# A change to a kernel

A Trainium2 kernel in raw Bass. Each change is traced through the code before it is run; then its result is given, and at the end why.

## The inputs

From the reference program:

~~~python
D_MODEL = 1024
BATCH = 1
SEQ = 1024
DEPTH = 1
GRID_W = 64
CTX_LEN = 256
N_MOD = 6
DIFF_HEADS = 4
DIFF_DH = 64
DIFF_VD = 2 * DIFF_DH
ATTN_WIDTH = DIFF_HEADS * DIFF_VD
HY_WIDTH = D_MODEL - ATTN_WIDTH
HY_ORDER = 2
HY_DIRS = 2
HY_EMB_DIM = 33
HY_BANDS = (HY_EMB_DIM - 1) // 2
HY_FILTER_ORDER = 64
HY_DECAY_TARGET = 1e-2
HY_FAST_DECAY_PCT = 0.3
HY_SLOW_DECAY_PCT = 1.5
Q_COLS = DIFF_HEADS * 2 * DIFF_DH
K_COLS = Q_COLS
V_COLS = ATTN_WIDTH
HY_COLS = (HY_ORDER + 1) * HY_WIDTH
IN_COLS = Q_COLS + K_COLS + V_COLS + HY_COLS
MIX_WIDTH = ATTN_WIDTH + HY_WIDTH
D_FF = 2816
SHORT_CONV = 3
ROPE_BASE = 10000.0
QBLOCK = 128
EPS = 1e-6
F32 = jnp.float32
CHUNK = 64
LEFT_CHUNKS = 8
HEAD_DIM = 64
N_HEADS_A = 8
N_HEADS_B = 8
WIDTH_A = N_HEADS_A * HEAD_DIM
WIDTH_B = N_HEADS_B * HEAD_DIM
MAX_REL = 128
N_REL = 2 * MAX_REL + 1
QUERY_BLOCK = 128
CONV_WIDTH = 3
IN_WIDTH = 3 * WIDTH_A + 3 * WIDTH_B + 2 * D_MODEL
_drawn_inputs = setup_inputs
def setup_inputs(seed=0):
    out = dict(first_inputs(seed))
    for name, value in second_inputs(seed + 1).items():
        if name != "x":
            out[name + "_2"] = value
    return out
def setup_inputs(seed=0):
    import zlib
    import numpy as np
    out = dict(_drawn_inputs(seed))
    spreads = {}
    factors = {'b_mod': 3.11,
     'norm_mix': 8.0,
     'norm_ffn': 8.0,
     'lam_q1': 8.0,
     'lam_k1': 8.0,
     'lam_q2': 5.138,
     'lam_k2': 22.221,
     'subln': 8.0,
     'hy_conv_b': 5.324,
     'hy_freq': 8.0,
     'hy_norm': 8.0,
     'ffn_conv_b': 8.0,
     'norm1_g_2': 5.795,
     'q_norm_g_2': 8.0,
     'k_norm_g_2': 8.0,
     'rel_bias_2': 6.343,
     'norm2_g_2': 3.804,
     'ffn_conv_b_2': 7.855}
    for name, (base, spread) in spreads.items():
        noise = np.random.default_rng([zlib.crc32(name.encode()), seed]).standard_normal(out[name].shape)
        drawn = base * np.exp(spread * noise) if base else spread * noise
        out[name] = __import__('jax').numpy.asarray(drawn.astype(out[name].dtype))
    for name, factor in factors.items():
        out[name] = (out[name] * factor).astype(out[name].dtype)
    return out
~~~

## The kernel

This version passes the check below. Parts that the changes do not touch are left out, as marked.

~~~python
from contextlib import ExitStack
import math
import numpy as np
import concourse.bass as bass
from concourse import mybir
F32 = mybir.dt.float32
F32R = mybir.dt.float32r
ALU = mybir.AluOpType
ACT = mybir.ActivationFunctionType
AX = mybir.AxisListType
DFF = 2816
NF = DFF // 128
# ... lines 13 to 81 left out
    def mark(self, *key):
        self.count += self.by
        assert self.final or key not in self.value, key
        assert not self.final or self.value[key] == self.count, key
        self.value[key] = self.count
        return self.sem, self.by
    def at(self, *key):
        assert not self.final or key in self.value, key
        return self.sem, self.value.get(key, self.by)
# ... lines 91 to 94 left out
class Dry:
    def then_inc(self, *a):
        return self
# ... lines 98 to 104 stand in the diff
    def wait_ge(self, sem, value):
        if self.seen.get(id(sem), 0) < value:
            self.seen[id(sem)] = value
            self.x.wait_ge(sem, value)
# ... lines 109 to 115 left out
        self.activation = x.activation
class Vector(Engine):
    def __init__(self, x):
# ... lines 119 to 125 stand in the diff
        self.tensor_tensor, self.memset, self.affine_select, self.dma_start = x.tensor_tensor, x.memset, x.affine_select, x.dma_start
class Sync(Engine):
    def __init__(self, x):
# ... lines 129 to 179 left out
def load_weights(k, e, upto):
    while k.next_load < min(upto + 1, len(k.sched)):
# ... lines 182 to 187 left out
        if b is not None:
# ... lines 189 to 191 left out
            elif before == "unit":
                e.wait_ge(*k.low.at(b, None))
            elif before == "first":
                e.wait_ge(*sums_of(k, b + 1).at(b + 1, "s4"))
                if (b + 1, "m2") in k.pieces.index:
                    e.wait_ge(*k.low.at(b + 1, "m2"))
            elif before in DOWN_KINDS:
# ... lines 199 to 201 left out
                else:
                    e.wait_ge(*k.low.at(b, down_parts(k.sched[b][1], before)[-1]))
            else:
                e.wait_ge(*k.low.at(b, "m4"))
# ... lines 206 to 225 left out
def pair_sums(k, e, j):
    signal = sums_of(k, j)
    a, b, SX = k.RAW[:, k.slot[j - 1], :], k.RAW[:, k.slot[j], :], k.SX
    before = j - 2 if k.sched[j - 2][2] in PRODUCTS else None
    e.wait_ge(*k.raw[k.slot[j - 1]].at(j - 1))
    e.wait_ge(*k.raw[k.slot[j]].at(j))
    if before:
        e.wait_ge(*k.low.at(before, "m5"))
# ... lines 234 to 237 left out
    if before:
        e.wait_ge(*k.low.at(before, "m3"))
# ... lines 240 to 266 left out
def split_high(k, e, upto, done=None):
# ... lines 268 to 270 left out
    while k.next_high <= last:
# ... lines 272 to 282 left out
        e.activation(part_slot(k, p)[0], src, ACT.Copy).then_inc(*k.high.mark(j, x))
def split_low(k, e, upto, done=None):
# ... lines 285 to 287 left out
    while k.next_low <= last:
# ... lines 289 to 296 left out
        e.wait_ge(*k.high.at(j, x))
        e.tensor_tensor(lo, part_source(k, j, x)[0], hi.bitcast(F32), ALU.subtract).then_inc(*k.low.mark(j, x))
# ... lines 299 to 312 left out
def take(k, e, name, i):
# ... lines 314 to 320 left out
    e.wait_ge(*(k.in_table[k.pieces.pos[p] // 2 % N_HL].at(j) if k.sched[j][2] == "table" else k.low.at(j, None)))
    return j, *part_slot(k, k.pieces.index[j, None])
def take_part(k, e, j, x):
    e.wait_ge(*k.low.at(j, x))
# ... lines 325 to 329 left out
def blk(i, n=128):
    return slice(i * n, (i + 1) * n)
# ... lines 332 to 342 left out
def pe_start(k, e):
    s, PS, H = k.start, k.PS, k.H
    P = k.pairs_start
    free = {b: [] for b in range(8)}
# ... lines 347 to 349 left out
    e.wait_ge(*s.dve.at("ones"))
    e.wait_ge(*s.dve.at("lam_qk", 1))
    e.matmul(PS[:, 6, 0:2], k.ones[0:64, :], k.lt[:, :], start=True, stop=True).then_inc(*s.pe.mark("lam"))
    free[6] = [s.act.at("lam")]
# ... lines 354 to 363 left out
        free[b] = [s.dve.at("arg", i, 0)]
# ... lines 365 to 374 left out
        free[b] = free[b + 1] = [s.dve.at("hw", o, mt)]
# ... lines 376 to 390 left out
        free[6], free[7] = [s.act.at("mod", o)], [s.dve.at("modc", o)]
# ... lines 392 to 453 left out
    s, PS, H = k.start, k.PS, k.H
# ... lines 455 to 538 left out
def dve_start(k, e):
    s, PS, H = k.start, k.PS, k.H
# ... lines 541 to 552 left out
    lamb = k.lamb
# ... lines 554 to 572 left out
    def low(o, mt):
        e.wait_ge(*s.act.at("hi", o, mt))
        e.tensor_tensor(H[:, 1, mt, :], k.eo[:, mt % 2, :], H[:, 0, mt, :].bitcast(F32), ALU.subtract).then_inc(*s.dve.mark("lo", o, mt))
# ... lines 576 to 587 left out
        e.tensor_tensor(eo[:, 512:1024], hw[:, 0:512], hw[:, 512:1024], ALU.subtract).then_inc(*s.dve.mark("odd", o, mt))
# ... lines 589 to 594 left out
    for o in range(2):
# ... lines 596 to 609 left out
        for i in range(8):
# ... lines 611 to 629 left out
            if i == 3 - o:
                at, bias = blk(o, 8), k.small[:, b0 + 8 * o:b0 + 8 * o + 8]
# ... lines 632 to 664 left out
def sp_start(k, e):
    s, A = k.start, k.A
    e.dma_start(k.small[:, :], A["small"][:, :]).then_inc(*k.in_small.mark(0))
    e.dma_start(k.ident[:, :], A["ident"][:, :]).then_inc(*k.in_small.mark(1))
# ... lines 669 to 682 left out
    for i in range(8):
        e.dma_start(k.X[:, i, :], A["xT"][i]).then_inc(*k.in_x[i].mark(0))
# ... lines 685 to 702 left out
    before = k.slots_qkv[key][1]
# ... lines 704 to 709 left out
def pe_qkv(k, e, free):
    s, PS, H, Hc = k.qkv, k.PS, k.H, k.Hc
# ... lines 712 to 726 left out
    free[6], free[7] = [k.start.act.at("mod", 1)], [k.start.dve.at("modc", 1)]
# ... lines 728 to 755 left out
    free[0], free[1] = [s.dve.at("vc")], [s.act.at("vc")]
    def rope(n, h):
# ... lines 758 to 761 left out
        e.matmul(PS[:, 6, :], k.perm[:, :], k.ev[:, sl, blk(h, 512)], start=True, stop=True).then_inc(*s.pe.mark("rope", n, h))
        free[6] = [s.dve.at("rsin", n, h)]
# ... lines 764 to 777 left out
        free[b] = free[b + 1] = [s.act.at("rope", n)]
# ... lines 779 to 797 left out
        free[b] = free[b + 1] = [s.dve.at("hy", n, 1)]
# ... lines 799 to 802 left out
    free[7] = [s.dve.at("modx")]
    return free
def act_qkv(k, e):
    s, PS, H, Hc = k.qkv, k.PS, k.H, k.Hc
# ... lines 807 to 811 left out
    for i in range(8):
        e.wait_ge(*s.dve.at("c", i))
        e.activation(Hc[:, 0, i, :], k.xc[:, i, :], ACT.Identity, bias=k.modc[:, i:i + 1]).then_inc(*s.act.mark("c_hi", i))
# ... lines 815 to 818 left out
    for i in range(0, 8, 2):
        sl = k.slots_qkv["v", i // 2][0]
        e.activation(k.ev[:, sl, 512:1024], PS[:, i + 1, :], ACT.Copy).then_inc(*s.act.mark("v", i))
    split_high(k, e, units[6])
    e.wait_ge(*s.pe.at("vc", 3))
    e.activation(k.ev[:, k.slots_qkv["vc",][0], 512:1024], PS[:, 1, :], ACT.Copy).then_inc(*s.act.mark("vc"))
    for n in range(8):
# ... lines 826 to 829 left out
        e.activation(k.ev[:, sl, :], k.two(P["qk", n]), ACT.Copy, scale=0.125 if n < 4 else 1.0).then_inc(*s.act.mark("rope", n))
    cb, cw = SOFF["hy_conv_b"], SOFF["hy_conv_w"]
    for n in range(12):
# ... lines 833 to 836 left out
        e.activation(o, k.two(P["hy", n]), ACT.Identity, bias=k.small[:, cb + n:cb + n + 1], scale=k.small[:, cw + 12 + n:cw + 13 + n]).then_inc(*s.act.mark("hy", n))
    split_high(k, e, units[27])
def dve_qkv(k, e):
    s, PS, H, Hc = k.qkv, k.PS, k.H, k.Hc
# ... lines 841 to 860 left out
    for i in range(0, 8, 2):
        sl = k.slots_qkv["v", i // 2][0]
        e.tensor_copy(k.ev[:, sl, 0:512], PS[:, i, :]).then_inc(*s.dve.mark("v", i))
# ... lines 864 to 880 left out
    e.tensor_copy(k.ev[:, k.slots_qkv["vc",][0], 0:512], PS[:, 0, :]).then_inc(*s.dve.mark("vc"))
    def rope(n):
# ... lines 883 to 885 left out
        for h in range(2):
            sl = blk(h, 512)
            e.wait_ge(*s.pe.at("rope", n, h))
            e.tensor_tensor(k.ev[:, a, sl], PS[:, 6, :], k.rope[:, 1, sl], ALU.mult).then_inc(*s.dve.mark("rsin", n, h))
        e.wait_ge(*s.dve.at("rsin", n, 1))
        e.tensor_tensor(k.ev[:, a, :], k.ev[:, a, :], k.ev[:, b, :], ALU.add).then_inc(*s.dve.mark("radd", n))
    for n in range(8):
# ... lines 893 to 896 left out
        if n >= 4:
# ... lines 898 to 900 left out
            e.tensor_copy(k.ev[:, sl, 0:256], PS[:, P["kc", n], 0:256]).then_inc(*s.dve.mark("kc", n))
    cw = SOFF["hy_conv_w"]
    mods = iter(range(8, 32))
    for n in range(12):
# ... lines 905 to 909 left out
        o, p = k.ev[:, k.slots_qkv["hy", n][0], :], k.two(P["hy", n])
# ... lines 911 to 918 left out
    e.tensor_tensor(k.modx[:, 16:48], k.mv[:, 0, 16:48], k.small[:, b0 + 16:b0 + 48], ALU.add).then_inc(*s.dve.mark("modx"))
    e.wait_ge(*s.dve.at("modx"))
    e.scalar_tensor_tensor(k.gsc[:, 16:24], k.modx[:, 32:40], 1.0, k.small[:, nf:nf + 8], ALU.add, ALU.mult).then_inc(*s.dve.mark("g_ffn"))
# ... lines 922 to 928 stand in the diff
def pool_qkv(k, e):
    s = k.qkv
    def store(key, dst, src):
        sl = k.slots_qkv[key][0]
        before = k.slots_qkv[key][1]
# ... lines 934 to 939 left out
    for i in range(0, 8, 2):
# ... lines 941 to 943 left out
        store(("v", i // 2), k.d_v[2 + i:4 + i].rearrange("t p n -> p t n"), k.ev[:, sl, :].rearrange("p (t n) -> p t n", t=2))
    e.wait_ge(*s.dve.at("vc"))
    e.wait_ge(*s.act.at("vc"))
    store(("vc",), k.d_v[0:2].rearrange("t p n -> p t n"), k.ev[:, k.slots_qkv["vc",][0], :].rearrange("p (t n) -> p t n", t=2))
    def rope(n):
# ... lines 949 to 952 left out
        e.tensor_tensor(k.ev[:, b, :], k.ev[:, a, :], k.rope[:, 0, :], ALU.mult).then_inc(*s.pool.mark("rcos", n))
        e.wait_ge(*s.dve.at("radd", n))
        store(("rope", n, 0), k.d_q[n] if n < 4 else k.d_k[n - 4][:, 256:1280], k.ev[:, a, :])
    for n in range(8):
        if n:
            rope(n - 1)
        if n >= 4:
            e.wait_ge(*s.dve.at("kc", n))
            store(("kc", n), k.d_k[n - 4][:, 0:256], k.ev[:, k.slots_qkv["kc", n][0], 0:256])
# ... lines 962 to 969 left out
    for n in range(12):
        e.wait_ge(*s.dve.at("hy", n, 1))
        store(("hy", n), k.d_hy[n], k.ev[:, k.slots_qkv["hy", n][0], :])
# ... lines 973 to 977 left out
    e.dma_start(k.xc, k.A["ctxT"].rearrange("k p n -> p k n")).then_inc(*k.in_ctx.mark(1))
    e.dma_start(k.rope[:, :, :], k.A["rope"][:, :, :]).then_inc(*k.in_rope.mark(0))
    e.dma_start(k.perm[:, :], k.A["perm"][:, :]).then_inc(*k.in_rope.mark(1))
# ... lines 981 to 988 stand in the diff
    def claim(b):
        for x in free[b]:
            e.wait_ge(*x)
    def scores(j):
        h, t = j // 8, j % 8
        e.wait_ge(*k.in_head[h % 2].at(h, 2))
        for c, (a, b) in enumerate(CHUNKS):
            for m in range(2):
# ... lines 997 to 1003 stand in the diff
        claim(6)
# ... lines 1005 to 1154 stand in the diff
    e.memset(k.power1[:, :], -0.5).then_inc(*s.pool.mark("power"))
# ... lines 1156 to 1174 stand in the diff
    s, PS, H, QR = k.hyena, k.PS, k.H, k.QR
    def claim(b):
        for x in free[b]:
            e.wait_ge(*x)
    for o in range(2):
        for c, banks in [(0, range(6)), (1, range(6)), (2, range(6)), (0, (6, 7)), (1, (6, 7)), (2, (6, 7)), (3, range(8))]:
            e.wait_ge(*s.dve.at("plus", o, c))
            e.wait_ge(*(s.pool.at("minus", 0, c) if o == 0 and c < 3 else s.dve.at("minus", o, c)))
            for b in banks:
                claim(b)
                x = e.transpose(PS[:, b, blk(c)], mirror_slot(k, c)[:, blk(b)], k.ident[:, :])
                if c == 3:
                    x.then_inc(*s.pe.mark("turn", o, 3, b))
            if c < 3 and banks[-1] == 7:
                x.then_inc(*s.pe.mark("turn", o, c))
# ... lines 1190 to 1216 left out
        for c in range(4):
# ... lines 1218 to 1220 left out
            for ft, pm in order:
# ... lines 1222 to 1228 left out
                if pm and ft == 7:
                    x.then_inc(*s.pe.mark("odd", o, c))
# ... lines 1231 to 1233 left out
def act_hyena(k, e):
    s, PS, H, QR = k.hyena, k.PS, k.H, k.QR
    after(e, *k.att1.every())
    unit = k.unit_hyena
    for o in range(2):
        for b in range(8):
            pm, st = b // 4, b % 4
            if o:
                e.wait_ge(*s.pe.at("inv", 0, 3))
            e.wait_ge(*s.pe.at("turn", o, 3, b))
            e.activation(H[:, 0, 4 + st, blk(pm, 512)], PS[:, b, :], ACT.Copy).then_inc(*s.act.mark("p_hi", o, b))
        for ft in range(8):
# ... lines 1246 to 1248 left out
            e.activation(QR[:, 0, ft, :], k.tp[:, ft % 2, :], ACT.Copy).then_inc(*s.act.mark("q_hi", o, ft))
# ... lines 1250 to 1253 left out
        def square(c):
# ... lines 1255 to 1259 left out
            e.activation(k.tp[:, min(c, 1), :], k.z[:, c, :], ACT.Square).then_inc(*s.act.mark("sq", c))
        for c in range(4):
            e.wait_ge(*s.pe.at("odd", o, c))
            e.activation(k.Hf[:, 1, 4 + c, 0:512], PS[:, 2 * c + 1, :], ACT.Copy).then_inc(*s.act.mark("odd", o, c))
# ... lines 1264 to 1272 left out
    for h in range(2):
        for c in range(4):
            e.wait_ge(*s.dve.at("out", h, c))
            e.activation(H[:, 0, 4 + c, blk(h, 512)], k.z[:, c, blk(h, 512)], ACT.Copy).then_inc(*s.act.mark("hi", h, c))
def dve_hyena(k, e):
    s, PS, H, QR = k.hyena, k.PS, k.H, k.QR
# ... lines 1279 to 1289 left out
    for o in range(2):
        for b in range(8):
            pm, st = b // 4, b % 4
# ... lines 1293 to 1324 left out
        for c in range(4):
            a, b_ = PS[:, 2 * c, :], k.Hf[:, 1, 4 + c, 0:512]
            e.wait_ge(*s.act.at("odd", o, c))
# ... lines 1328 to 1336 left out
            elif c > 1:
                e.wait_ge(*s.act.at("sq", c - 1))
# ... lines 1339 to 1342 left out
    e.wait_ge(*s.act.at("sq", 3))
# ... lines 1344 to 1349 left out
    e.reciprocal(k.rh[:, :], k.rh[:, :]).then_inc(*s.dve.mark("norm_inv"))
# ... lines 1351 to 1360 left out
def pool_hyena(k, e):
    s = k.hyena
    z, tp, kt, H = k.z, k.tp, k.kt, k.H
    after(e, *k.att1.every())
    def load_k(o, ft):
        q = ft % 2
        e.wait_ge(*(s.dve.at("q", o, ft - 2) if ft >= 2 else s.pe.at("turn", o, 2) if ft == 0 else s.pe.at("turn", o, 3, 7)))
# ... lines 1368 to 1390 left out
def sp_hyena(k, e):
# ... lines 1392 to 1395 left out
    e.wait_ge(*k.att1.pe.at("turn", 31, 2))
# ... lines 1397 to 1402 left out
        both = [(n, h) for h in range(2) for n in range(3)] if begun else [(n, h) for n in range(3) for h in range(2)]
# ... lines 1404 to 1412 left out
    s, PS, H = O.s, k.PS, k.H
# ... lines 1414 to 1448 left out
        if O.starts(t) and n not in held or t >= 6:
# ... lines 1450 to 1480 left out
    s, H = O.s, k.H
# ... lines 1482 to 1494 left out
def high(e, O, i, to, x):
    if O.shcol is None:
        return e.activation(to, x, ACT.Copy)
    return e.activation(to, x, ACT.Identity, bias=O.shcol(i))
# ... lines 1499 to 1502 left out
def factor(k, e, O, h):
    s = O.s
    e.wait_ge(*s.pe.at("norm", h))
    e.tensor_scalar(k.rn[:, h, :], k.PS[0:4, 6 + h, 0:128], 1.0 / 1024, EPS, ALU.mult, ALU.add).then_inc(*s.dve.mark("norm", h))
    e.wait_ge(*s.act.at("norm", h))
    e.reciprocal(k.rn[:, h, :], k.rn[:, h, :]).then_inc(*s.dve.mark("norm_inv", h))
def scaled(k, e, O, i, h):
    s, x = O.s, res(k, i, h)
    e.wait_ge(*s.pe.at("spread", h))
    e.wait_ge(*k.st_res[h].at(s, 7))
    e.scalar_tensor_tensor(x, x, O.gcol(i), k.PS[:, 6 + h, :], ALU.mult, ALU.mult).then_inc(*s.dve.mark("o", i, h))
def dve_halves(k, e, O):
    s, PS, H = O.s, k.PS, k.H
    if O.shcol is not None:
        e.tensor_tensor(k.gsc[:, 32:36], k.modx[:, 28:32], k.modx[:, 24:28], ALU.subtract).then_inc(*s.dve.mark("shifts"))
    def low(i):
        e.wait_ge(*s.act.at("hi", i, 0))
        less(e, O, i, H[:, 1, i, 0:512], res(k, i, 0), H[:, 0, i, 0:512].bitcast(F32)).then_inc(*s.dve.mark("lo", i, 0))
# ... lines 1521 to 1627 left out
        self.s, self.up, self.down, self.second, self.gate, self.O, self.first = s, up, down, second, gate, O, first
# ... lines 1629 to 1643 left out
    s, PS, O = F.s, k.PS, F.O
# ... lines 1645 to 1648 left out
        free[b] = [up_left(F, x, i)]
# ... lines 1650 to 1664 left out
    free = half_sum(k, e, O, free, 1)
    pre1(1)
    free = half_spread(k, e, O, free, 1)
# ... lines 1668 to 1681 left out
def act_up(k, e, F):
    s, PS, O = F.s, k.PS, F.O
# ... lines 1684 to 1689 left out
    def middle(i, ab):
# ... lines 1691 to 1703 left out
        e.activation(k.cv2[:, :] if ab else k.hid2[:, i % KEEP, :], k.rows[:, ab, :], ACT.Identity,
                     bias=k.small[:, cb + f:cb + f + 1], scale=w).then_inc(*s.act.mark("middle", i, ab))
# ... lines 1706 to 1762 left out
    s, PS, O = F.s, k.PS, F.O
# ... lines 1764 to 1986 left out
    s, PS = F.s, k.PS
# ... lines 1988 to 2014 left out
        free[d] = [s.dve.at("x", "m3", d)]
# ... lines 2016 to 2040 left out
    before = {"m2": "m1", "m5": "m7", "m4": "m6"}.get(x)
# ... lines 2042 to 2113 left out
def mid_squares(k, e, F, h, d):
# ... lines 2115 to 2118 left out
    for w in range(2):
# ... lines 2120 to 2126 left out
        e.activation(k.accs[:, w, :] if d == 0 else mid_slot(k, d, w), res(k, dt, h), ACT.Square,
                     scale=k.sm("final_norm", dt) if w else 1.0).then_inc(*s.act.mark("sq", h, d, w))
# ... lines 2129 to 2142 left out
        free[b] = [s.dve.at("fac", h, 2 if w else 1)]
# ... lines 2144 to 2149 left out
    s, PS, r, r1 = k.mid, k.PS, k.RR[:, 0, :], mid_r1(k, h)
# ... lines 2151 to 2153 left out
    e.tensor_scalar(r, PS[:, MID_BANKS[0], :], EPS / 1024, EPS * EPS, ALU.mult, ALU.add).then_inc(*s.dve.mark("fac", h, 0))
    e.tensor_scalar(r1, PS[:, MID_BANKS[0], :], 1.0 / 1024, EPS, ALU.mult, ALU.add).then_inc(*s.dve.mark("fac", h, 1))
    e.wait_ge(*s.pe.at("sum", h, 1))
    e.wait_ge(*s.dve.at("fac", h, 0))
    e.scalar_tensor_tensor(r, PS[:, MID_BANKS[1], :], 1.0 / 1024, r, ALU.mult, ALU.add).then_inc(*s.dve.mark("fac", h, 2))
# ... lines 2159 to 2213 left out
    s, PS, H = k.proj2, k.PS, k.H
# ... lines 2215 to 2356 left out
    before = k.slots_proj2[key][1]
# ... lines 2358 to 2360 left out
    sl, before = k.slots_proj2[key]
# ... lines 2362 to 2377 left out
    s, PS = k.proj2, k.PS
# ... lines 2379 to 2390 left out
        free[2] = [s.dve.at("m", i)]
    free = pe_values(k, e, F, 0, free)
    free = pe_values(k, e, F, 1, free)
# ... lines 2394 to 2450 left out
def dve_proj2(k, e):
    s, PS = k.proj2, k.PS
# ... lines 2453 to 2459 left out
    def scale(i, a):
# ... lines 2461 to 2519 left out
    at = k.in_pair[s]
# ... lines 2521 to 2641 left out
def value_sums(g):
    br, p, t = UNITS[2 * g]
    kbs = range(max(0, t - 4) if br == 0 else 0, t + 2)
    cols = {kb: slice(128 if kb > t else 0, 128 if br == 0 and kb == t - 4 else 256) for kb in kbs}
    return [(kb, cols[kb]) for kb in [t] + [kb for kb in kbs if kb != t]]
def pe_att2(k, e, free):
    s, PS = k.att2, k.PS
# ... lines 2649 to 2651 left out
    def scores(u):
        br, p, t = UNITS[u]
        lo, n = span(br, t)
        pn, g, at = 4 * br + p, u // 2, score_at(u)
        e.wait_ge(*k.in_pair[pn % 2].at(pn, 1))
        e.wait_ge(*k.in_q[g % 2].at(g))
        for a in range(0, n, 512):
            w = min(512, n - a)
            for hh in range(2):
                b, r = 2 * hh + (at + a) // 512, slice(64 * hh, 64 * hh + 64)
                claim(b)
                x = e.matmul(PS[:, b, 0:w], k.q2[r, g % 2, blk(t % 2)], k.k2[r, pn % 2, lo * 128 + a:lo * 128 + a + w],
                             start=True, stop=br == 0 or a + w < n)
                free[b] = [s.dve.at("biased", u, hh) if br == 0 else s.act.at("take", u, hh)]
                if br == 0 and a + w == n:
                    x.then_inc(*s.pe.mark("s", u, hh))
        if br:
            e.wait_ge(*k.proj2.act.at("mask"))
            c = at + n - 128
            for hh in range(2):
                e.matmul(PS[:, 2 * hh + c // 512, c % 512:c % 512 + 128], k.identr[:, :], k.maskr[:, :], start=False, stop=True).then_inc(*s.pe.mark("s", u, hh))
    def turn(u, xs):
        br, p, t = UNITS[u]
        for x in xs:
            if x >= len(k.turns_att2[u]):
                continue
            heads, c, w, b, eng = k.turns_att2[u][x]
            claim(b)
            for i, hh in enumerate(heads):
                e.wait_ge(*(s.act.at("exp", u, hh) if br == 0 else s.pool.at("w", u, hh)))
                src = k.E2 if br == 0 else k.Sc
                for q in range(w):
                    y = e.transpose(PS[:, b, blk(w * i + q)], src[:, slot(u, hh), blk(c + q)], k.ident[:, :])
            y.then_inc(*s.pe.mark("turn", u, x))
            free[b] = [turned(k, u, x)]
    def values_of(g, half):
        br, p, t = UNITS[2 * g]
        pn, b = 4 * br + p, values_bank(g)
        sums = value_sums(g)
        m = len(sums) // 2
        if half == 0:
            for u in (2 * g, 2 * g + 1):
                for x in range(len(k.turns_att2[u])):
                    e.wait_ge(*turned(k, u, x))
            claim(b)
        for i, (kb, cols) in list(enumerate(sums))[m * half:m + m * half]:
            for hh in range(2):
                r = slice(64 * hh, 64 * hh + 64)
                x = e.matmul(PS[r, b, cols], k.v2[:, pn % 2, kb, r], k.WT2[:, g % 2, hh, kb, cols], start=(i == 0), stop=(i == 2 * m - 1),
                             skip_group_check=True)
        if half == 0:
            return
        free[b] = [s.dve.at("o", g) if br == 0 else s.dve.at("o_lo", g)]
        if br == 0:
            e.wait_ge(*s.dve.at("inv", 2 * g + 1))
            for i in range(2):
                for hh in range(2):
                    c = 2 * hh + i
                    x = e.matmul(PS[64 * hh:64 * hh + 64, b, blk(2 + i)], k.rr[:, g % 2, c:c + 1].to_broadcast([128, 64]), k.ident[:, :],
                                 start=True, stop=True, skip_group_check=True)
        x.then_inc(*s.pe.mark("pv", g))
# ... lines 2713 to 2724 left out
def act_att2(k, e):
    s, PS, H = k.att2, k.PS, k.H
    st, E, Sc = k.st2, k.E2, k.Sc
    def exponents(u, hh):
        br, p, t = UNITS[u]
        n, sl = span(br, t)[1], slot(u, hh)
        if br == 0:
            ev = E[:, sl, 0:n]
            e.wait_ge(*s.dve.at("max", u, hh))
            if u >= 3:
                e.wait_ge(*s.dve.at("inv", u - 3))
            e.activation(ev, ev, ACT.Exp, bias=st[:, sl, 0:1], accum_out=st[:, sl, 1:2]).then_inc(*s.act.mark("exp", u, hh))
            return
        z = scores_of(k, u, hh)
        slot_free(k, e, u, hh)
        e.wait_ge(*s.pe.at("s", u, hh))
        e.activation(E[:, sl, 0:n], z, ACT.Sigmoid, scale=-1.0).then_inc(*s.act.mark("keep", u, hh))
        e.wait_ge(*s.dve.at("biased", NU // 2 - 1, 1))
        e.activation(Sc[:, sl, 0:n], z, ACT.Sigmoid).then_inc(*s.act.mark("take", u, hh))
    def turn(u, xs):
        for x in xs:
            if x < len(k.turns_att2[u]) and k.turns_att2[u][x][4] == "act":
                to, src = turn_out(k, u, x)
                if u == 0:
                    after(e, *k.st_ev)
                if u >= 4:
                    e.wait_ge(*s.pe.at("pv", u // 2 - 2))
                e.wait_ge(*s.pe.at("turn", u, x))
                e.activation(to, src, ACT.Copy).then_inc(*s.act.mark("turn", u, x))
# ... lines 2754 to 2758 left out
    def high(g):
        br, p, t = UNITS[2 * g]
        if br == 0:
            e.wait_ge(*s.dve.at("o", g))
            src = k.Rb2[:, :]
        else:
            e.wait_ge(*s.pe.at("pv", g))
            src = PS[:, values_bank(g), 0:256]
        e.activation(H[:, 0, 4 * br + p, blk(t // 2, 256)], src, ACT.Copy).then_inc(*s.act.mark("o_hi", g))
# ... lines 2768 to 2790 left out
def dve_att2(k, e):
    s, PS, H = k.att2, k.PS, k.H
    st, E, B = k.st2, k.E2, k.B
    e.wait_ge(*k.proj2.pe.at("m4", NP2 - 1))
    def biased(u, hh):
# ... lines 2796 to 2799 left out
        ev = E[:, sl, 0:n]
# ... lines 2801 to 2825 left out
    def turn(u, xs):
        for x in xs:
            if x < len(k.turns_att2[u]) and k.turns_att2[u][x][4] == "dve":
                to, src = turn_out(k, u, x)
                if u >= 4:
                    e.wait_ge(*s.pe.at("pv", u // 2 - 2))
                e.wait_ge(*s.pe.at("turn", u, x))
                e.tensor_copy(to, src).then_inc(*s.dve.mark("turn", u, x))
    def scale(g):
        e.wait_ge(*s.act.at("r", g))
        e.tensor_tensor(k.Rb2[:, :], PS[:, 6 + g % 2, 0:256], k.Rb2[:, :], ALU.mult).then_inc(*s.dve.mark("o", g))
    def low(g):
        br, p, t = UNITS[2 * g]
        at = blk(t // 2, 256)
        src = k.Rb2[:, :] if br == 0 else PS[:, values_bank(g), 0:256]
        e.wait_ge(*s.act.at("o_hi", g))
        e.tensor_tensor(H[:, 1, 4 * br + p, at], src, H[:, 0, 4 * br + p, at].bitcast(F32), ALU.subtract).then_inc(*s.dve.mark("o_lo", g))
# ... lines 2843 to 2873 left out
def pool_att2(k, e):
    s, E, Sc = k.att2, k.E2, k.Sc
    for u in range(NU + 2):
# ... lines 2877 to 2884 left out
        if u + 1 < NU and UNITS[u + 1][0] == 1:
            n = span(1, UNITS[u + 1][2])[1]
            for hh in range(2):
# ... lines 2888 to 2891 left out
                e.tensor_tensor(tk, tk, E[:, sl, 1:n], ALU.mult).then_inc(*s.pool.mark("w", u + 1, hh))
# ... lines 2893 to 2895 left out
    s, PS, H = k.branch, k.PS, k.H
# ... lines 2897 to 2913 left out
def act_branch(k, e):
    s, H = k.branch, k.H
# ... lines 2916 to 2918 left out
    for n in range(8):
        e.wait_ge(*s.pe.at("br", 7, 1))
        e.wait_ge(*s.pool.at("mixed", n))
        e.activation(H[:, 0, n, :], k.mixed[:, n, :], ACT.Copy).then_inc(*s.act.mark("hi", n))
def dve_branch(k, e):
    s, H = k.branch, k.H
    after(e, *k.att2.every())
    def low(n):
        if n % 3 != 2:
            e.wait_ge(*s.act.at("hi", n))
            e.tensor_tensor(H[:, 1, n, :], k.mixed[:, n, :], H[:, 0, n, :].bitcast(F32), ALU.subtract).then_inc(*s.dve.mark("lo", n))
# ... lines 2930 to 2941 left out
    s, H = k.branch, k.H
# ... lines 2943 to 2960 left out
    free = pe_start(k, e)
    free = pe_qkv(k, e, free)
    free = pe_att1(k, e, free)
    free = pe_hyena(k, e, free)
    free = pe_halves(k, e, k.O1, free)
    free = pe_up(k, e, k.F1, free)
    free = pe_down(k, e, k.F1, free)
    free = pe_proj2(k, e, k.F1, free)
    free = pe_att2(k, e, free)
    free = pe_branch(k, e, free)
    free = pe_halves(k, e, k.O2, free)
    free = pe_up(k, e, k.F2, free)
# ... lines 2973 to 3030 left out
def build(nc, A, OUT):
    with ExitStack() as ctx:
# ... lines 3033 to 3036 left out
        k.start, k.qkv, k.att1, k.hyena = Stage(sem, "start"), Stage(sem, "qkv"), Stage(sem, "att1"), Stage(sem, "hyena")
# ... lines 3038 to 3040 left out
        k.high, k.low = Signal(sem("weights_high")), Signal(sem("weights_low"))
        k.sums, k.sums_dve = Signal(sem("weights_sums")), Signal(sem("weights_sums_dve"))
# ... lines 3043 to 3066 left out
        k.nothing = (k.low.sem, 1)
# ... lines 3068 to 3074 left out
        k.H = keep("H", [128, 2, 8, 1024], F32R)
# ... lines 3076 to 3078 left out
        k.ident, k.ones, k.pick = keep("ident", [128, 128]), keep("ones", [128, 128]), keep("pick", [128, 20])
        k.modx, k.modc, k.gsc = keep("modx", [128, 48]), keep("modc", [128, 16]), keep("gsc", [128, 40])
        k.lamb, k.csl, k.sg, k.lt = keep("lamb", [128, 8]), keep("csl", [128, 8, 2]), keep("sgc", [128, 16]), keep("lt", [64, 2])
        rest = base - (base - place[0]) // 512 * 512
        def stage(at, *tensors):
            out = []
            for name, shape, dt in tensors:
                out.append(nc.alloc_sbuf_tensor_at(name, shape, dt, offset=rest + at))
                at += -(-4 * math.prod(shape[1:]) // 32) * 32
            assert rest + at <= nc.sbuf_usable_end, (name, rest + at)
            return out
        k.X, k.Rx, k.Rc = stage(0, ("Xp", [128, 8, 1024], F32), ("Rx", [128, 1024], F32), ("Rc", [128, 256], F32))
        k.w4, k.dl, k.zf, k.w1, k.w23, k.fcol, k.h3, k.win, k.hw, k.eo, k.ks, k.ko, k.skip = stage(
# ... lines 3092 to 3097 left out
        k.xc0 = k.ko[:, :, :].rearrange("p a n -> p (a n)").rearrange("p (k n) -> p k n", k=8)
        k.q1, k.k1, k.v1, k.Hc, k.rope, k.perm = stage(
            37888, ("q1", [128, 2, 1024], F32), ("k1", [128, 2, 1280], F32), ("v1", [128, 2, 10, 128], F32),
# ... lines 3101 to 3110 stand in the diff
        k.HTf, k.SX, k.s1, k.u2, k.u4, k.rows, k.cv2, k.hs2, k.hid2 = stage(
            0, ("HTf", [128, 3, 2, 4, 512], F32), ("SX", [128, 3, 512], F32), ("s1", [128, 512], F32), ("u2", [128, 512], F32),
            ("u4", [128, 512], F32), ("rows", [128, 2, 1024], F32), ("cvr", [128, 1024], F32), ("hsr", [128, 3, 2, 512], F32R),
            ("hidr", [128, KEEP, 1024], F32))
        k.hs3, = stage(49152, ("hs3", [128, 2, 512], F32R))
        k.s2 = ([k.Hf[:, a, 4 + q, 512:1024] for a in range(2) for q in range(4)] + [k.HTf[:, 0, 0, 3, :], k.HTf[:, 0, 1, 3, :], k.s1[:, :]])
        k.s1pre, k.xt, k.acc2, k.rn = stage(73728, ("s1pre", [128, 6, 512], F32), ("xt", [128, 4, 512], F32),
                                            ("acc2r", [128, 2, 512], F32), ("rn", [4, 2, 128], F32))
        k.q2, k.k2, k.v2, k.Sc, k.E2, k.WT2, k.identr, k.maskr, k.Rb2, k.rr, k.st2 = stage(
# ... lines 3120 to 3123 left out
        k.RR, k.mt, k.accs, k.ev2, k.mask2, k.rq, k.sel = stage(
            55296, ("RR", [128, 3, 512], F32), ("mt", [128, 4, 512], F32), ("accs", [128, 2, 512], F32),
            ("ev2", [128, 6, 1024], F32), ("mask2", [128, 128], F32), ("rq", [32, 128], F32), ("sel", [128, 512], F32))
        k.s1p, k.u2p, k.u4p, k.sqt = stage(55296, ("s1p", [128, 512], F32), ("u2p", [128, 512], F32), ("u4p", [128, 512], F32), ("sqt", [128, 2, 1024], F32))
        k.xs, = stage(61440, ("xs", [128, 2, 1024], F32))
        k.mixed, k.gt = stage(0, ("mixed", [128, 8, 1024], F32), ("gt", [128, 4, 1024], F32))
        k.PS = ctx.enter_context(nc.psum_tensor("PS", [128, 8, 512], F32))
# ... lines 3131 to 3182 left out
def parts(table):
# ... lines 3184 to 3186 left out
    high = rounded(table)
# ... lines 3188 to 3245 left out
        for st in range(4):
# ... lines 3247 to 3312 left out
~~~

## The check

Each version is built for the chip and then run in the instruction-level simulator with its race detector on. The run must end, and the outputs must be finite and agree with the reference within bounds. A version can fail by a data race, a semaphore race, a deadlock, NaN or inf, wrong values, a read of memory that it has not written, or a refusal by the build. The simulator fills memory that was never written with NaN and refuses most reads of bytes that still belong to an earlier tile.

## Change 1, to the kernel above

~~~diff
--- before.py
+++ after.py
@@ -98,7 +98,7 @@
     def op(self, *a, **k):
         return self
     wait_ge = matmul = transpose = activation = tensor_tensor = tensor_scalar = scalar_tensor_tensor = op
-    tensor_copy = tensor_reduce = tensor_tensor_scan = reciprocal = memset = affine_select = dma_start = op
+    tensor_copy = tensor_reduce = tensor_tensor_reduce = tensor_tensor_scan = reciprocal = memset = affine_select = dma_start = op
 class Engine:
     def __init__(self, x):
         self.x, self.seen = x, {}
@@ -119,7 +119,7 @@
         super().__init__(x)
         self.tensor_tensor, self.tensor_scalar, self.scalar_tensor_tensor = x.tensor_tensor, x.tensor_scalar, x.scalar_tensor_tensor
         self.tensor_copy, self.tensor_reduce, self.tensor_tensor_scan = x.tensor_copy, x.tensor_reduce, x.tensor_tensor_scan
-        self.reciprocal, self.memset = x.reciprocal, x.memset
+        self.reciprocal, self.memset, self.tensor_tensor_reduce = x.reciprocal, x.memset, x.tensor_tensor_reduce
 class Gpsimd(Engine):
     def __init__(self, x):
         super().__init__(x)
@@ -922,7 +922,7 @@
 def load_head(k, e, h):
     s = h % 2
     if h >= 2:
-        e.wait_ge(*k.att1.pe.at("pv", 4 * (h - 2) + 3))
+        e.wait_ge(*k.att1.pe.at("pv", 8 * (h - 2) + 7))
     e.dma_start(k.q1[:, s, :], k.d_q[h]).then_inc(*k.in_head[s].mark(h, 0))
     e.dma_start(k.k1[:, s, :], k.d_k[h]).then_inc(*k.in_head[s].mark(h, 1))
     e.dma_start(k.v1[:, s], k.d_v[:, :, blk(h)].rearrange("t p n -> p t n")).then_inc(*k.in_head[s].mark(h, 2))
@@ -981,8 +981,12 @@
 CHUNKS = [(0, 512), (512, 1024), (1024, 1280)]
 def wide(k, m):
     return k.PS[:, 3 * m:3 * m + 3, :].rearrange("p a n -> p (a n)")[:, 0:1280]
-def pair_at(j, n):
-    g, odd = divmod(j - 2 - n, 2)
+def weights_of(k, j, m):
+    if m:
+        return k.E1[:, j % 2, 1, :]
+    return k.E1c[:, :] if j % 3 == 2 else k.E1[:, j % 3, 0, :]
+def pair_of(it, n):
+    g, odd = divmod(it - n, 2)
     return g if not odd and 0 <= g < 16 else None
 def pe_att1(k, e, free):
     s, PS = k.att1, k.PS
@@ -997,7 +1001,7 @@
                 claim(3 * m + c)
                 r = slice(64 * m, 64 * m + 64)
                 x = e.matmul(PS[:, 3 * m + c, 0:b - a], k.q1[r, h % 2, blk(t)], k.k1[r, h % 2, a:b], start=True, stop=True)
-                free[3 * m + c] = [s.act.at("exp", j, m)]
+                free[3 * m + c] = [s.dve.at("max", j, m)]
                 if c == 2:
                     x.then_inc(*s.pe.mark("s", j, m))
     def turn(j, c):
@@ -1005,150 +1009,154 @@
         e.wait_ge(*s.dve.at("w", j))
         n = 4 if c < 2 else 2
         for q in range(n):
-            x = e.transpose(PS[:, 6, blk(q)], k.E1[:, j % 2, 0, blk(4 * c + q)], k.ident[:, :])
+            x = e.transpose(PS[:, 6, blk(q)], weights_of(k, j, 0)[:, blk(4 * c + q)], k.ident[:, :])
         x.then_inc(*s.pe.mark("turn", j, c))
-        free[6] = [(s.dve if c else s.act).at("turn", j, c)]
-    def values_of(g, kbs):
+        free[6] = [turned1(k, j, c)]
+    def values(j, kbs):
         if kbs[0] == 0:
             claim(7)
-        for j in (2 * g, 2 * g + 1):
             for c in range(3):
-                e.wait_ge(*(s.dve if c else s.act).at("turn", j, c))
+                e.wait_ge(*turned1(k, j, c))
         for kb in kbs:
-            x = e.matmul(PS[:, 7, 0:256], k.v1[:, g // 4 % 2, kb, :], k.WT1[:, g % 2, kb, :], start=(kb == 0), stop=(kb == 9))
+            x = e.matmul(PS[:, 7, 0:128], k.WT1[:, j % 2, kb, :], k.v1[:, j // 8 % 2, kb, :], start=(kb == 0), stop=(kb == 9))
         if kbs[-1] == 9:
-            x.then_inc(*s.pe.mark("pv", g))
-            free[7] = [s.act.at("sq", g)]
-    def norms(g):
+            x.then_inc(*s.pe.mark("pv", j))
+            free[7] = [s.act.at("o", j)]
+    def rows_out(g):
         claim(7)
-        if g < 16:
-            for t in range(2):
-                x = e.matmul(PS[:, 7, 256 + t:257 + t], k.sq1[:, g % 2, blk(t)], k.ones[:, 0:1], start=True, stop=True)
-            free[7] = [s.act.at("ss", g)]
-        if g:
-            e.wait_ge(*s.pool.at("r", g - 1))
-            for t in range(2):
-                i = 2 * (g - 1) + t
-                x = e.matmul(PS[:, 7, blk(t)], k.fac1[:, 1, i:i + 1].to_broadcast([128, 128]), k.ident[:, :], start=True, stop=True)
-            free[7] = [s.act.at("r", g - 1)]
-        x.then_inc(*s.pe.mark("norms", g))
+        e.wait_ge(*s.pool.at("o", g))
+        for t in range(2):
+            x = e.transpose(PS[:, 7, 256 + 128 * t:384 + 128 * t], k.O1t[:, (2 * g + t) % 4, :], k.ident[:, :])
+        x.then_inc(*s.pe.mark("out", g))
+        free[7] = [s.act.at("out", g)]
     scores(0)
-    for j in range(37):
-        if j + 1 < 32:
-            scores(j + 1)
-        if j < 32:
-            turn(j, 0)
-        if j >= 4 and j % 2 == 0:
-            norms((j - 4) // 2)
-        g = (j - 2) // 2
-        if 2 <= j < 34 and j % 2:
-            values_of(g, [5, 6, 7])
-        if j < 32:
-            turn(j, 1)
-        if 2 <= j < 34:
-            values_of(g, [8, 9] if j % 2 else [0, 1, 2, 3, 4])
-        if j < 32:
-            turn(j, 2)
+    scores(1)
+    for it in range(36):
+        if 1 <= it < 33:
+            turn(it - 1, 0)
+        if 2 <= it < 34:
+            values(it - 2, [0, 1, 2, 3])
+        if 1 <= it < 33:
+            turn(it - 1, 1)
+        if 2 <= it < 34:
+            values(it - 2, [4, 5, 6, 7, 8, 9])
+        if pair_of(it, 5) is not None:
+            if it < 34:
+                free[7] = []
+            rows_out(pair_of(it, 5))
+        if it + 2 < 32:
+            scores(it + 2)
+        if 1 <= it < 33:
+            turn(it - 1, 2)
     return free
+def turned1(k, j, c):
+    return (k.att1.dve if c == 1 else k.att1.act).at("turn", j, c)
+def turn_out1(k, j, c):
+    n = 4 if c < 2 else 2
+    return k.WT1[:, j % 2, 4 * c:4 * c + n, :], k.PS[:, 6, 0:128 * n].rearrange("p (k n) -> p k n", k=n)
 def act_att1(k, e):
     s, PS, H = k.att1, k.PS, k.H
-    st, E, O, sq = k.st1, k.E1, k.O1t, k.sq1
+    st, O, fac = k.st1, k.O1t, k.fac1
     after(e, *k.qkv.every())
     for n in range(6, 12):
         e.wait_ge(*k.st_ev[k.slots_qkv["hy", n][0]].at("hy", n))
     def exponents(j, m):
-        sj = j % 2
+        sj, ev = j % 2, weights_of(k, j, m)
+        e.wait_ge(*s.dve.at("max", j, m))
+        sums = fac[:, 2, j:j + 1] if m == 0 else st[:, sj, 2:3]
+        e.activation(ev, ev, ACT.Exp, bias=st[:, sj, m:m + 1], scale=-1.0, accum_out=sums).then_inc(*s.act.mark("exp", j, m))
+    def turn(j, c):
         if j >= 2:
-            e.wait_ge(*(s.pe.at("turn", j - 2, 2) if m == 0 else s.dve.at("w", j - 2)))
-        e.wait_ge(*s.dve.at("max", j, m))
-        sums = k.fac1[:, 2, j:j + 1] if m == 0 else st[:, sj, 2:3]
-        e.activation(E[:, sj, m, :], wide(k, m), ACT.Exp, bias=st[:, sj, m:m + 1], accum_out=sums).then_inc(*s.act.mark("exp", j, m))
-    def turn(j):
-        g = j // 2
+            e.wait_ge(*s.pe.at("pv", j - 2))
+        e.wait_ge(*s.pe.at("turn", j, c))
+        e.activation(*turn_out1(k, j, c), ACT.Copy).then_inc(*s.act.mark("turn", j, c))
+    def leave(j):
+        p = PS[:, 7, 0:128]
+        e.wait_ge(*(s.pe.at("out", (j - 3) // 2) if j >= 3 and j % 2 else s.pe.at("pv", j)))
+        e.activation(k.sq1[:, j % 2, :], p, ACT.Square, accum_out=fac[:, 0, j:j + 1]).then_inc(*s.act.mark("ss", j))
+        if j >= 4:
+            e.wait_ge(*s.pe.at("out", (j - 4) // 2))
+        e.activation(O[:, j % 4, :], p, ACT.Copy).then_inc(*s.act.mark("o", j))
+    def rows_out(g):
+        e.wait_ge(*s.pe.at("out", g))
         if g >= 2:
-            e.wait_ge(*s.pe.at("pv", g - 2))
-        e.wait_ge(*s.pe.at("turn", j, 0))
-        e.activation(k.WT1[:, g % 2, 0:4, blk(j % 2)], PS[:, 6, :].rearrange("p (k n) -> p k n", k=4), ACT.Copy).then_inc(*s.act.mark("turn", j, 0))
-    def leave(g):
-        p = PS[:, 7, 0:256]
-        e.wait_ge(*s.pe.at("pv", g))
-        if g >= 4:
-            e.wait_ge(*s.pool.at("o_lo", g - 4))
-        e.activation(O[:, g % 4, :], p, ACT.Copy).then_inc(*s.act.mark("o", g))
-        if g >= 2:
-            e.wait_ge(*s.pe.at("norms", g - 2))
-        e.activation(sq[:, g % 2, :], p, ACT.Square).then_inc(*s.act.mark("sq", g))
-    def norms(g):
-        e.wait_ge(*s.pe.at("norms", g))
-        if g < 16:
-            e.activation(k.fac1[:, 0, blk(g, 2)], PS[:, 7, 256:258], ACT.Copy).then_inc(*s.act.mark("ss", g))
-        if g:
-            if g >= 3:
-                e.wait_ge(*s.pool.at("o", g - 3))
-            e.activation(k.Rb1[:, (g - 1) % 2, :], PS[:, 7, 0:256], ACT.Copy, scale=k.lamb[:, 4:5]).then_inc(*s.act.mark("r", g - 1))
+            e.wait_ge(*s.pool.at("o_lo", g - 2))
+        e.activation(k.OT1[:, g % 2, :], PS[:, 7, 256:512], ACT.Copy, scale=k.lamb[:, 4:5]).then_inc(*s.act.mark("out", g))
     def high(g):
-        e.wait_ge(*s.pool.at("o", g))
-        e.activation(H[:, 0, g // 4, blk(g % 4, 256)], O[:, g % 4, :], ACT.Copy).then_inc(*s.act.mark("o_hi", g))
+        e.wait_ge(*s.act.at("out", g))
+        e.activation(H[:, 0, g // 4, blk(g % 4, 256)], k.OT1[:, g % 2, :], ACT.Copy).then_inc(*s.act.mark("o_hi", g))
     for m in range(2):
         exponents(0, m)
-    for j in range(38):
-        if pair_at(j, 5) is not None:
-            high(pair_at(j, 5))
-        if pair_at(j, 2) is not None:
-            leave(pair_at(j, 2))
-        if j < 32:
-            turn(j)
-        if 4 <= j < 38 and j % 2 == 0:
-            norms((j - 4) // 2)
-        if j + 1 < 32:
-            for m in range(2):
-                exponents(j + 1, m)
+    for it in range(36):
+        if 1 <= it < 33:
+            turn(it - 1, 0)
+        if it + 1 < 32:
+            exponents(it + 1, 0)
+        if 2 <= it < 34:
+            leave(it - 2)
+        if pair_of(it, 5) is not None:
+            rows_out(pair_of(it, 5))
+        if it + 1 < 32:
+            exponents(it + 1, 1)
+        if 1 <= it < 33:
+            turn(it - 1, 2)
+        if pair_of(it, 5) is not None:
+            high(pair_of(it, 5))
 def dve_att1(k, e):
-    s, PS = k.att1, k.PS
-    st, E, fac = k.st1, k.E1, k.fac1
+    s = k.att1
+    st, fac = k.st1, k.fac1
     after(e, *k.qkv.every())
     for n in range(6, 12):
         e.wait_ge(*k.st_ev[k.slots_qkv["hy", n][0]].at("hy", n))
+    nil = st[:, 0, 7:8]
+    e.memset(nil, 0.0).then_inc(*s.dve.mark("nil"))
+    e.wait_ge(*s.dve.at("nil"))
     def most(j, m):
         e.wait_ge(*s.pe.at("s", j, m))
         if j >= 2:
             e.wait_ge(*s.act.at("exp", j - 2, m))
-        e.tensor_reduce(st[:, j % 2, m:m + 1], wide(k, m), AX.X, ALU.max, negate=True).then_inc(*s.dve.mark("max", j, m))
-    def combine(j):
+        if m and j >= 2:
+            e.wait_ge(*s.dve.at("w", j - 2))
+        elif j >= 3:
+            e.wait_ge(*s.pe.at("turn", j - 3, 2))
+        e.tensor_tensor_reduce(weights_of(k, j, m), wide(k, m), nil.to_broadcast([128, 1280]), -1.0, 3.0e38, ALU.add, ALU.min,
+                               st[:, j % 2, m:m + 1]).then_inc(*s.dve.mark("max", j, m))
+    def factor(j):
         sj = j % 2
         e.wait_ge(*s.act.at("exp", j, 0))
         e.wait_ge(*s.act.at("exp", j, 1))
         e.reciprocal(st[:, sj, 3:4], st[:, sj, 2:3]).then_inc(*s.dve.mark("inv", j))
         e.wait_ge(*s.dve.at("inv", j))
         e.scalar_tensor_tensor(st[:, sj, 4:5], fac[:, 2, j:j + 1], st[:, sj, 3:4], k.lamb[:, 3:4], ALU.mult, ALU.mult).then_inc(*s.dve.mark("lam", j))
+    def combine(j):
+        w = weights_of(k, j, 0)
         e.wait_ge(*s.dve.at("lam", j))
-        e.scalar_tensor_tensor(E[:, sj, 0, :], E[:, sj, 1, :], st[:, sj, 4:5], E[:, sj, 0, :], ALU.mult, ALU.add).then_inc(*s.dve.mark("w", j))
-    def turn(j, c):
-        g = j // 2
-        if g >= 2:
-            e.wait_ge(*s.pe.at("pv", g - 2))
-        n = 4 if c < 2 else 2
-        e.wait_ge(*s.pe.at("turn", j, c))
-        e.tensor_copy(k.WT1[:, g % 2, 4 * c:4 * c + n, blk(j % 2)], PS[:, 6, 0:128 * n].rearrange("p (k n) -> p k n", k=n)).then_inc(*s.dve.mark("turn", j, c))
+        e.scalar_tensor_tensor(w, weights_of(k, j, 1), st[:, j % 2, 4:5], w, ALU.mult, ALU.add).then_inc(*s.dve.mark("w", j))
+    def turn(j):
+        if j >= 2:
+            e.wait_ge(*s.pe.at("pv", j - 2))
+        e.wait_ge(*s.pe.at("turn", j, 1))
+        e.tensor_copy(*turn_out1(k, j, 1)).then_inc(*s.dve.mark("turn", j, 1))
     def squares_of(g):
         at = blk(g, 2)
         e.scalar_tensor_tensor(fac[:, 3, at], fac[:, 2, at], EPS, fac[:, 2, at], ALU.mult, ALU.mult).then_inc(*s.dve.mark("eps", g))
         e.wait_ge(*s.dve.at("eps", g))
-        e.wait_ge(*s.act.at("ss", g))
+        e.wait_ge(*s.act.at("ss", 2 * g + 1))
         e.scalar_tensor_tensor(fac[:, 3, at], fac[:, 0, at], 1.0 / 128, fac[:, 3, at], ALU.mult, ALU.add).then_inc(*s.dve.mark("ss", g))
     for m in range(2):
         most(0, m)
-    for j in range(36):
-        if j < 32:
-            combine(j)
-        if j + 1 < 32:
-            for m in range(2):
-                most(j + 1, m)
-        if j < 32:
-            turn(j, 1)
-            turn(j, 2)
-        if pair_at(j, 2) is not None:
-            squares_of(pair_at(j, 2))
+    for it in range(34):
+        if it + 1 < 32:
+            most(it + 1, 0)
+            most(it + 1, 1)
+        if it < 32:
+            factor(it)
+        if 1 <= it < 33:
+            turn(it - 1)
+        if it < 32:
+            combine(it)
+        if pair_of(it, 3) is not None:
+            squares_of(pair_of(it, 3))
 def pool_att1(k, e):
     s, fac, O, H = k.att1, k.fac1, k.O1t, k.H
     after(e, *k.qkv.every())
@@ -1156,19 +1164,26 @@
     e.wait_ge(*s.pool.at("power"))
     for n in range(3):
         load_table(k, e, n)
+    def scaled(g):
+        at = blk(g, 2)
+        e.wait_ge(*s.dve.at("ss", g))
+        e.tensor_tensor(fac[:, 1, at], fac[:, 3, at], k.power1[:, :], ALU.pow).then_inc(*s.pool.mark("r", g))
+        e.wait_ge(*s.pool.at("r", g))
+        for j in (2 * g, 2 * g + 1):
+            e.wait_ge(*s.act.at("o", j))
+            x = e.tensor_tensor(O[:, j % 4, :], O[:, j % 4, :], fac[:, 1, j:j + 1].to_broadcast([128, 128]), ALU.mult)
+        x.then_inc(*s.pool.mark("o", g))
+    def low(g):
+        e.wait_ge(*s.act.at("o_hi", g))
+        e.tensor_tensor(H[:, 1, g // 4, blk(g % 4, 256)], k.OT1[:, g % 2, :], H[:, 0, g // 4, blk(g % 4, 256)].bitcast(F32),
+                        ALU.subtract).then_inc(*s.pool.mark("o_lo", g))
     for g in range(17):
-        if g and g % 4 == 0 and g < 12:
+        if g in (4, 8):
             load_head(k, e, g // 4 + 1)
         if g < 16:
-            at = blk(g, 2)
-            e.wait_ge(*s.dve.at("ss", g))
-            e.tensor_tensor(fac[:, 1, at], fac[:, 3, at], k.power1[:, :], ALU.pow).then_inc(*s.pool.mark("r", g))
+            scaled(g)
         if g:
-            o, at = O[:, (g - 1) % 4, :], blk((g - 1) % 4, 256)
-            e.wait_ge(*s.act.at("r", g - 1))
-            e.tensor_tensor(o, o, k.Rb1[:, (g - 1) % 2, :], ALU.mult).then_inc(*s.pool.mark("o", g - 1))
-            e.wait_ge(*s.act.at("o_hi", g - 1))
-            e.tensor_tensor(H[:, 1, (g - 1) // 4, at], o, H[:, 0, (g - 1) // 4, at].bitcast(F32), ALU.subtract).then_inc(*s.pool.mark("o_lo", g - 1))
+            low(g - 1)
 def mirror_slot(k, c):
     return k.tp[:, c, :] if c < 2 else k.kt[:, c - 2, :]
 def pe_hyena(k, e, free):
@@ -3101,10 +3116,11 @@
             ("Hc", [128, 2, 8, 256], F32R), ("rope", [128, 2, 1024], F32), ("perm", [128, 128], F32))
         k.xc = k.k1[:, :, :].rearrange("p a n -> p (a n)")[:, 0:2048].rearrange("p (k n) -> p k n", k=8)
         k.ev, k.macc = k.X[:, 0:6], [k.X[:, 6], k.X[:, 7]]
-        k.E1, k.sq1, k.Rb1, k.st1, k.fac1, k.power1 = stage(
-            74752, ("E1", [128, 2, 2, 1280], F32), ("sq1", [128, 2, 256], F32), ("Rb1", [128, 2, 256], F32), ("st1", [128, 2, 8], F32),
+        k.E1, k.sq1, k.st1, k.fac1, k.power1 = stage(
+            74752, ("E1", [128, 2, 2, 1280], F32), ("sq1", [128, 2, 128], F32), ("st1", [128, 2, 8], F32),
             ("fac1", [128, 4, 32], F32), ("power1", [128, 2], F32))
-        k.WT1, k.O1t = stage(0, ("WT1", [128, 2, 10, 256], F32), ("O1t", [128, 4, 256], F32))
+        k.WT1, k.O1t, k.OT1, k.E1c = stage(
+            0, ("WT1", [128, 2, 10, 128], F32), ("O1t", [128, 4, 128], F32), ("OT1", [128, 2, 256], F32), ("E1c", [128, 1280], F32))
         k.QR, k.tp = stage(0, ("QR", [128, 2, 8, 1024], F32R), ("tp", [128, 2, 1024], F32))
         k.z, k.kt, k.rh = stage(74752, ("z", [128, 4, 1024], F32), ("kt", [128, 2, 1024], F32), ("rh", [4, 256], F32))
         k.HT, = stage(0, ("HT", [128, 3, 2, 4, 512], F32R))
~~~

### Trace

1. Hunks in order.
- `Dry` and `Vector` gain `tensor_tensor_reduce`.
- `load_head` waits on "pv" 8(h-2)+7, since "pv" is now counted per j.
- `weights_of` gives three m=0 slots (E1[0,0], E1[1,0], E1c) and two m=1 slots; `pair_of(it,n)` is new.
- `scores`: banks 0-5 are freed by dve "max".
- PE: `turn` uses bank 6, `values` bank 7 cols 0:128, `rows_out` bank 7 cols 256:512; new loop order.
- ACT: exp in place in SBUF; `turn` c=0,2; `leave`, `rows_out`, `high`.
- DVE: `nil`, fused `most`, `factor`, `combine`, `turn` c=1, `squares_of`.
- Pool: `scaled`, `low`.
- Allocations: WT1, O1t and sq1 shrink; OT1 and E1c are new; Rb1 is removed.

2. Space. The stage at 0 takes 10240+2048+2048+5120 = 19456 bytes, below q1 at 37888 and below the old 24576. The stage at 74752 shrinks. E1c and OT1 lie over X/ev bytes, and their writers (DVE, ACT) first pass `after(e, *k.qkv.every())` and the `st_ev` waits, for an area the old WT1/O1t already covered.

3. Values of `most`. On the reading out = (scores+0)·(-1) with a min accumulation from 3e38, st[m] = -max. Exp with scale -1 and that bias gives exp(s - max), which is correct. The argument order cannot be confirmed from the printed lines, and the Trainium skill does not say. One input is PSUM and one SBUF, which is legal. `nil` is st[:,0,7]; other writes touch columns 0-4 only, and the wait on "nil" precedes its first read.

4. Bank 7 by trips. PE at trip `it` runs values(it-2), then rows_out(g) at it=5+2g, so it = 5..35.
- Even j: values(j) claims act "o" j-1 or "out". At it=4, values(2) claims o(1). At it=6, values(4) claims act out(0), which ACT issues after leave(3) at it=5, so the count also covers o(3).
- Odd it<34: `free[7] = []`, so rows_out(g) writes cols 256:512 straight after values(j), j=2g+3. Could ACT be reading the bank then? leave(j) for odd j≥3 waits on pe "out" (j-3)//2 = g, which is after those transposes. Earlier reads, o(j-1), were claimed by values(j). Closed.
- Do the transposes spoil the sum in 0:128? They may clear the has_written bits, but the group ended at kb 9 and bits are not data. The next group begins with start=True.
- it=35: g=15, no reset, the claim is o(31), set by values(31)... corrected: at it=33 rows_out(14) set free[7] to act out(14). ACT issues leave(31) before rows_out(14) at it=33, so that count covers o(31).
- In ACT `leave`, "ss" precedes "o", so waiting on "o" covers both reads.

5. Deadlock check on rows_out(0) at PE it=5. It needs pool o(0), which needs dve ss(0) (DVE it=3), which needs act ss(1) (ACT it=3, waiting on pe pv(1), PE it=3). Free.
- ACT it=5 runs turn(4,0), exp(6,0), leave(3). exp(6,0) needs max(6,0) (DVE it=5), which needs s(6) (PE it=4) and turn(3,2) (PE it=4). Free.
- PE it=4 scores(6) claims max(5,m) (DVE it=4); most(5,1) needs exp(3,1) (ACT it=2), w(3) and turn(2,2) (PE it=3). Free.
- PE turn(j,1) then turn(j,2): turn(j,2) claims dve turn(j,1), which is at DVE it=j+1 after most(j+2) and factor(j+1). most(j+2) needs s(j+2), PE it=j; factor(j+1) needs exp(j+1,1), ACT it=j. Both are earlier.
- PE turn(j,0) at it=j+1 claims act turn(j-1,2), end of ACT it=j. Free.
- Pool low(g-1) follows scaled(g). PE rows_out(g) needs pool o(g), behind low(g-2), which needs o_hi(g-2) at ACT it=2g+1, earlier than 2g+5. ACT rows_out(g) waits on o_lo(g-2), which is behind scaled(g-1), and that is satisfied.
- load_head(2) at g=4 waits on pv(7) (PE it=9). It sits after low(2), which needs o_hi(2) at ACT it=9. Head 2 is needed by scores(16) at PE it=14. Head 3 at g=8 waits on pv(15), and scores(24) comes at it=22. No cycle.

6. E slots.
- m=0 slot j%3 is overwritten by most(j,0), which waits on pe turn(j-3,2), the last reader. That transpose followed dve w(j-3).
- For m=1 and j≥2 the wait is w(j-2), the last reader of E1[sj,1].
- For m=1, j<2 neither branch applies (j<3), and these are first writes.
- Exp in place waits on max(j,m). combine(j) follows "lam", which follows both exps.

7. st columns.
- Column m is rewritten after exp(j-2,m).
- Column 2 is written by exp(j,1) and was read by inv(j-2). exp(j,1) waits max(j,1), which waits w(j-2), after lam and inv(j-2). Closed.
- Column 3 is written by inv(j) and was read by lam(j-2); DVE waited on lam(j-2) in combine.
- Column 4 is written by lam(j) and was read by w(j-2); DVE waited on w(j-2) in most(j,1), earlier in its stream.

8. WT1[j%2]. The copies wait on pv(j-2), and values(j) waits on all three `turned1` marks. With lhsT = WT (keys × queries) and rhs = v1, the output is queries × 128 values.

9. sq1[:, j%2] is a junk output. ACT writes it at leave(j) and again at leave(j+2). Is the write-after-write ordered by a wait? leave(j+2) waits on pv(j+2) or a later pe "out". values(j+2) claimed act o(j+1) or a later mark, whose count exceeds ss(j). The order holds through PE.

10. O1t[j%4].
- The ACT write waits pe out((j-4)//2), the transposes that read the slot, themselves after pool o.
- Pool scales after act o(j). Pool o(g) is marked on the second multiply only. Both multiplies keep each core on its own partitions and use different slots, and the count on the last one is taken to cover both.
- Pool waits on "r" before reading fac[1].

11. fac.
- fac[3] eps reads fac[2,2g:2g+2]; DVE waited on exp(2g+1,0) in factor at it=2g+1.
- fac[0] is read after act ss(2g+1), which also covers ss(2g).
- The norm O·(mean O² + eps·sum²)^-0.5 per query row matches the old formula.

12. OT1[g%2].
- The ACT write waits o_lo(g-2), which follows o_hi(g-2), so both readers are done.
- `high` waits on its own "out".
- After the transpose, partitions are value dims, so the scale lamb[:,4:5] multiplies each element once, as the old Rb1 path did.
- Columns t·128 correspond to query tile 2g+t, and H[g//4, blk(g%4,256)] matches j = 8h+t.

13. Hand-over. pe_hyena gets free[0..5] = max(31,m), free[6] = act turn(31,2) and free[7] = act out(15). These are the last readers of each bank. `sp_hyena` waits on pe turn(31,2), still the last reader of the m=0 slots. What it loads over lies in omitted lines. The mark ("turn",31,2) still exists.

14. Weighing. No unordered pair and no cycle was found in the printed lines. The riskiest access is the unclaimed rows_out write into bank 7, closed by `s.pe.at("out", (j - 3) // 2) if j >= 3 and j % 2`. Remaining doubt lies in the builder's handling of `tensor_tensor_reduce` and in the omitted hyena loads. The forecast is a pass.

Verdict before the run: it passes the check (chance of passing: 66 in 100).

### Result

The version passed the check. It also gave the right result on a Trainium2 chip.

## Why change 1 passed

A near version failed with a data race:

~~~text
PsumBankConflict: PSUM bank conflict (core 0): Activation READ(PS) and the earlier PE WRITE(PS) both use PSUM bank 7, partitions 0-31, and nothing orders them: the earlier instruction is PE instruction #1965 and engine Activation is only synchronized with PE instructions through #1963.
Prior Instruction I-2303 :  PE Matmult out=[dt.float32@PS_set+3968:[[4096, 128], [1, 128]]] in=[dt.float32@ident_54_set:[[128, 128], [1, 128]], dt.float32@O1t_92_set+128:[[512, 128], [1, 128]]] start_tensor_calc=True stop_tensor_calc=True is_transpose=True tile_size=(128, 128) tile_position=(0, 0)  update:S[att1_sums]++1
[cut]
~~~

From that version to this one:

~~~diff
--- before.py
+++ after.py
@@ -1073,5 +1073,5 @@
     def leave(j):
         p = PS[:, 7, 0:128]
-        e.wait_ge(*s.pe.at("pv", j))
+        e.wait_ge(*(s.pe.at("out", (j - 3) // 2) if j >= 3 and j % 2 else s.pe.at("pv", j)))
         e.activation(k.sq1[:, j % 2, :], p, ACT.Square, accum_out=fac[:, 0, j:j + 1]).then_inc(*s.act.mark("ss", j))
         if j >= 4:
~~~

The weakest place is PSUM bank 7, which `values` writes in columns 0:128 and `rows_out` in 256:512. For odd `it` from 5 to 33, `free[7] = []` lets the two `rows_out` transposes follow `values(j)` with no claim, j = 2g+3. ACT must therefore stay out of the bank until those transposes end. The line that ensures it is in `leave`: `s.pe.at("out", (j - 3) // 2) if j >= 3 and j % 2`, where (j-3)//2 = g.

The near version waited only on `s.pe.at("pv", j)`. The message names a PE transpose from `O1t_92_set+128` into `PS_set+3968`. That is 7·512+384, the second transpose of `rows_out`, from slot 1. It is PE #1965, while Activation was synchronized only through #1963, which fits the last `values` matmul, two instructions earlier. The ACT read is cut from the message; it is likely the Square in `leave(3)`.

The rule comes from the Trainium skill, page "PSUM — Partial Sum Buffer": two engines on one bank and quadrant collide even at disjoint columns, giving error 1004 and wrong reads. The message agrees. The near version on a chip: not run. `free[7] = []` also stands in the passing version, protected by this wait.

The trace in hindsight. Step 4 decided it: it asked whether ACT could read bank 7 during the unclaimed transposes and closed that with the "out" wait, the line the near version lacked. One slip in step 4, corrected in place: "the claim is o(31)"; at it=35 the claim is act out(14), set at it=33. Steps 2 and 13 rested on left-out lines (the qkv stores, the hyena loads), step 3 on a guessed argument order of `tensor_tensor_reduce`, step 10 on taking the last Pool multiply's mark to cover both. Correct values in the simulator and on the chip settle the argument order and the builder's acceptance; the simulator's detector flagged neither the hyena loads nor the Pool mark.

To carry over. When a change packs two PE outputs into different columns of one PSUM bank and drops the claim between them, check that the ACT or DVE reader of the first output waits on the mark of the last PE write to that bank, not on the mark of its own columns.
